# Two-layer network: gated linear recurrence, then latent attention, each with MLP

A Trainium2 kernel in Tile, and a series of changes to it. Each change is traced through the code, then its result is given.

Activations are stored feature-major in three chunks of 384 columns, and most large products split both operands into float32r high and low parts and run three matmuls into one of eight PSUM banks. The weight rows of `STREAM` pass through two `raw` slots and are split into `whi`/`wlo` slots, with `prefetch` and `done` keeping the stream a few pieces ahead of `group`. Many large activations live in `cpool` under the tags `C` (six slots) and `G` (three slots), and intermediate results such as `hid_d`, `xs_d`, `qn_d` and `o_d` pass through DRAM. The MLPs form two of the chunks by sums of quadrants and block products and the third plainly, while most norms are emitted by generators that `tick` and `need` advance. Dependencies and semaphore waits are derived from the traced accesses, and a tile waits for a slot of its tag at its first write.

## The inputs

The reference program's inputs, by name, type and shape:

~~~text
x_prompt: float32 [1, 128, 1024]
x_sample: float32 [1, 1024, 1024]
state_rglru: float32 [1, 1, 2, 1024]
cache_ckv: float32 [1, 1, 128, 256]
cache_kpe: float32 [1, 1, 128, 64]
c: float32 [1, 1024]
c_ctx: float32 [1024]
ada_w: float32 [2, 1024, 6144]
ada_b: float32 [2, 6144]
norm_mix: float32 [2, 1024]
norm_mlp: float32 [2, 1024]
mlp_w1: float32 [2, 1024, 4096]
mlp_w2: float32 [2, 4096, 1024]
rg_w_in: float32 [1, 1024, 2048]
rg_conv_w: float32 [1, 4, 1024]
rg_conv_b: float32 [1, 1024]
rg_wa: float32 [1, 2, 8, 128, 128]
rg_ba: float32 [1, 2, 1024]
rg_wx: float32 [1, 2, 8, 128, 128]
rg_bx: float32 [1, 2, 1024]
rg_lambda: float32 [1, 2, 1024]
rg_w_out: float32 [1, 1024, 1024]
mla_w_dqkv: float32 [1, 1024, 832]
mla_norm_q: float32 [1, 512]
mla_norm_kv: float32 [1, 256]
mla_w_uq: float32 [1, 512, 1536]
mla_w_ukv: float32 [1, 256, 2048]
mla_w_o: float32 [1, 1024, 1024]
final_norm: float32 [1024]
~~~

## The kernel

This version passes the check below. Parts that the changes do not touch are left out, as marked.

~~~python
import numpy as np
import concourse.bass as bass
import concourse.tile as tile
from concourse import bacc, mybir
from concourse.bass_utils import run_bass_kernel_spmd
F32 = mybir.dt.float32
F32R = mybir.dt.float32r
I32 = mybir.dt.int32
AF = mybir.ActivationFunctionType
ALU = mybir.AluOpType
AX = mybir.AxisListType
PSUM = bass.MemoryType.PSUM
D = 1024
NS = 1024
NP = 128
T = NS + NP
NK = NS + 2 * NP
CH = 384
NCH = 3
KT = D // 128
HEADS = 8
EPS = 1e-6
SCALE = float(192 ** -0.5)
VEC = {}
# ... lines 25 to 32 left out
NVEC = _o
def segs(c):
    return [(0, CH, 0)] if c < 2 else [(0, NS - 2 * CH, 0), (NS - 2 * CH, CH, 1)]
RG_Y = (5, 1, 2, 2, 2, 2, 2, 2)
RG_ORDER = [("x", 0), ("x", 1)]
# ... lines 38 to 42 left out
RG_STREAM = list(dict.fromkeys((_k, _n // 2 * 2 if _k == "g" else _n) for _k, _n, *_ in RG_ORDER))
def mlp_rows(p):
    up = [p + m // 4 * 8 + m % 4 for m in range(32) if m % 4 > 1]
    return up + [p + 60 + i for i in range(4)]
_n = len(RG_STREAM)
MLP1_ROW = _n + 97
STREAM = list(range(_n + 8)) + mlp_rows(_n + 8) + list(range(_n + 72, _n + 97)) + mlp_rows(MLP1_ROW)
ADA_ORDER = [(0, 5)] + [(1, _j) for _j in range(6)]
ADA_PE = [(_j, _k) for _j in (2, 3, 4) for _k in range(8)]
class Emit:
# ... lines 53 to 68 left out
    def alloc(self, **kw):
        p = self.tc.alloc_tile_pool(**kw)
        self.opened.append(p)
        return p
    def release(self, *pools):
        for p in pools:
            self.opened.remove(p)
            p.release()
    def prefetch(self, upto):
        nc = self.nc
        if self.wpx is None:
            upto = min(upto, len(RG_STREAM) + 3)
        while self.piece_i < min(upto, self.cap, len(STREAM)):
            raw = self.raw(STREAM[self.piece_i])
            eng = nc.vector if self.piece_i < len(RG_STREAM) else nc.gpsimd
            self.ready.append(self.wsplit(raw, eng))
            self.piece_i += 1
            self.ada_quota += self.ada_rate
            n = int(self.ada_quota)
            self.ada_quota -= n
            self.ada(n)
    def raw(self, row, pool=None, n=2):
        t = (pool or self.wp).tile([128, 1024], F32, tag="raw", name="raw", bufs=n)
        self.nc.sync.dma_start(t, self.I["wts"][row])
        return t
    def wslot(self):
        kind = self.wcycle[self.wi % len(self.wcycle)]
        self.wi += 1
        if kind == "c":
            t = self.cbig(F32R, "wc", "G").rearrange("p a b -> p (a b)")
            return t[:, :1024], t[:, 1024:2048]
        pool, n = {"wp": (self.wp, 3), "x": (self.wpx, 1), "u": (self.upx, 1)}[kind]
        return tuple(pool.tile([128, 1024], F32R, tag=t, name=t, bufs=n) for t in ("whi", "wlo"))
    def wsplit(self, raw, eng, n=1024):
        hi, lo = (t[:, :n] for t in self.wslot())
        self.split(hi, lo, raw, eng)
        return hi, lo
    def piece(self, i):
        self.prefetch(i + 1)
        return self.ready[i]
    def done(self, i, ahead=None):
        self.used.add(i)
        while self.oldest in self.used:
            self.oldest += 1
        self.prefetch(self.oldest + (ahead or (4 if self.wpx else 3)))
    def blk(self, piece, b):
        hi, lo = piece
        return hi[:, b * 128:(b + 1) * 128], lo[:, b * 128:(b + 1) * 128]
    def mm3(self, ps, w, h, first, last, **kw):
        nc = self.nc
        mm = nc.tensor.matmul(ps, lhsT=w[0], rhs=h[0], start=first, stop=False, **kw)
        if first and self.pin:
            self.tc.keep_in_program_order(mm)
        nc.tensor.matmul(ps, lhsT=w[0], rhs=h[1], start=False, stop=False, **kw)
        nc.tensor.matmul(ps, lhsT=w[1], rhs=h[0], start=False, stop=last, **kw)
    def bank(self, n=CH):
        t = self.pp.tile([128, 512], F32, tag="ps", name="ps", bufs=8)
        return t[:, :n]
    def cell(self, dt=F32, tag="cell", n=CH):
        if self.cells is None:
            return self.unit(tag)[:, :n]
        return self.cells.tile([128, n], dt, tag=tag, name=tag, bufs=3 if tag == "acc" else 4)
    def split(self, hi, lo, src, lo_eng=None):
        nc = self.nc
        nc.scalar.copy(out=hi, in_=src)
        (lo_eng or nc.vector).tensor_tensor(out=lo, in0=src, in1=hi.bitcast(F32), op=ALU.subtract)
    def ada_dot(self, w, l, j, k, *conds):
        for cond in conds:
            self.nc.vector.scalar_tensor_tensor(
                out=w if cond else self.junk, in0=w, scalar=1.0, in1=self.cb[cond],
                op0=ALU.mult, op1=ALU.mult, accum_out=self.mod[:, l, j, cond, k:k + 1],
            )
    def ada(self, n):
        for l, j, k in self.ada_jobs[:n]:
            w = self.wp.tile([128, 1024], F32, tag="raw", name="raw", bufs=2)
            n0 = (j * 8 + k) * 128
            self.nc.sync.dma_start(w, self.I["ada_wt"][l, n0:n0 + 128])
            self.ada_dot(w, l, j, k, 0, 1)
            if k == 7:
                self.mod_finish(l, j)
        del self.ada_jobs[:n]
    def ada_until(self, l, j):
        self.ada(sum(job[:2] <= (l, j) for job in self.ada_jobs))
    def ada_mm(self, ps, w, k):
        for i in range(2):
            self.nc.tensor.matmul(
                ps[i][0:2], lhsT=self.cs[:, :, k], rhs=w[:, i * 512:(i + 1) * 512], start=(k == 0), stop=(k == 7)
            )
    def ada_rows(self, ps):
        srow = self.unit("srow")[0:2, :1024]
        for i in range(2):
            self.nc.scalar.copy(out=srow[:, i * 512:(i + 1) * 512], in_=ps[i][0:2])
        return srow
    def ada_cols(self, l, j, srow):
        psm = self.bank(16)
        for k in range(8):
            self.nc.tensor.transpose(
                psm[:, 2 * k:2 * k + 2], srow[:, k * 128:(k + 1) * 128], self.ident[0:2, 0:2]
            )
        self.mod_finish(l, j, psm)
    def ada_late(self):
        for j, srow in self.rows:
            self.ada_cols(0, j, srow)
        self.rows = []
    def ada_pe(self, n):
        self.ada_late()
        for j, k in self.pe_jobs[:n]:
            w = self.rgt.tile([128, 1024], F32, tag="adaw", name="adaw", bufs=2)
# ... lines 177 to 183 left out
    def mod_finish(self, l, j, ps=None):
# ... lines 185 to 187 left out
        for cond in range(2):
# ... lines 189 to 191 left out
            if j in (1, 4):
# ... lines 193 to 195 left out
                )
    def sq_acc(self, st, src, i):
        nc = self.nc
        key = i % 2
        if key not in st:
            a = self.cell(tag="acc")
            nc.scalar.activation(out=a, in_=src, func=AF.Square)
            st[key] = a
        else:
            s = self.cell()
            nc.scalar.activation(out=s, in_=src, func=AF.Square)
            eng = nc.gpsimd if key and i < 6 else nc.vector
            eng.tensor_tensor(out=st[key], in0=st[key], in1=s, op=ALU.add)
    def rstd(self, st, width):
        nc = self.nc
        ps = self.bank(6)
        accs = list(st.values())
        for j in range(3):
            for i, a in enumerate(accs):
                nc.tensor.matmul(
                    ps[:, 2 * j:2 * j + 2], lhsT=a[:, j * 128:(j + 1) * 128], rhs=self.ones,
                    start=(i == 0), stop=(i == len(accs) - 1),
                )
        v = self.small.tile([128, 3], F32, tag="sv", name="sv")
        y = self.small.tile([128, 3], F32, tag="sy", name="sy", bufs=6)
        t = self.small.tile([128, 3], F32, tag="st", name="st")
        nc.vector.tensor_scalar(
            out=v, in0=ps.rearrange("p (j t) -> p j t", t=2)[:, :, 0], scalar1=1.0 / width, scalar2=EPS,
            op0=ALU.mult, op1=ALU.add,
        )
        nc.vector.tensor_scalar(
            out=t.bitcast(I32), in0=v.bitcast(I32), scalar1=1, scalar2=None, op0=ALU.logical_shift_right
        )
        nc.vector.tensor_scalar(
            out=y.bitcast(I32), in0=t.bitcast(I32), scalar1=-1.0, scalar2=float(0x5F3759DF),
            op0=ALU.mult, op1=ALU.add,
        )
        for _ in range(3):
            nc.vector.scalar_tensor_tensor(out=t, in0=y, scalar=-0.5, in1=v, op0=ALU.mult, op1=ALU.mult)
            nc.vector.tensor_tensor(out=t, in0=t, in1=y, op=ALU.mult)
            nc.vector.scalar_tensor_tensor(out=y, in0=t, scalar=1.5, in1=y, op0=ALU.add, op1=ALU.mult)
        return y
    def spread(self, y):
        nc = self.nc
        r = self.bank()
        for j in range(3):
            nc.tensor.transpose(
                r[:, j * 128:(j + 1) * 128], y[:, j:j + 1].to_broadcast([128, 128]), self.ident
            )
        return r
    def norm_mod(self, c, x, st, l, js, hi, lo, keep=False):
        nc = self.nc
        yield 4.0
        y = self.rstd(st, D)
        yield 5.0
        self.modulate(c, x, self.spread(y), l, js, hi, lo, keep=keep)
    def modulate(self, c, x, r, l, js, hi, lo, ks=range(KT), keep=False):
        for k in ks:
            for a, b, cond in segs(c):
                t = self.cell()[:, :b - a]
                sh = self.mod[:, l, js, cond, k:k + 1]
                self.scale_part(t, x[:, k, a:b], r[:, a:b], self.mod[:, l, js + 1, cond, k:k + 1])
                if not (keep and c == 1 and k < 4):
                    self.shift_part(t, hi[:, k, a:b], lo[:, k, a:b], sh)
                if keep and c < 2:
                    self.nc.scalar.activation(out=x[:, k, a:b], in_=t, func=AF.Identity, bias=sh, scale=1.0)
    def scale_part(self, out, x, r, sc):
        self.nc.vector.scalar_tensor_tensor(out=out, in0=x, scalar=sc, in1=r, op0=ALU.mult, op1=ALU.mult)
    def shift_part(self, t, hi, lo, sh):
        nc = self.nc
        nc.scalar.activation(out=hi, in_=t, func=AF.Identity, bias=sh, scale=1.0)
        nc.vector.scalar_tensor_tensor(
            out=lo, in0=t, scalar=sh, in1=hi.bitcast(F32), op0=ALU.add, op1=ALU.subtract
        )
    def cbig(self, dt, name, tag="C"):
        return self.cpool.tile([128, 8, CH], dt, tag=tag, name=name, bufs=6 if tag == "C" else 3)
    def hpair2(self, i):
        return tuple(self.cbig(F32R, n, t) for n, t in zip(("hhi", "hlo"), ("GG", "GC", "CC")[i]))
    def residual(self, c, m, ps, l, j):
        for a, b, cond in segs(c):
            self.nc.vector.scalar_tensor_tensor(
                out=self.X[c][:, m, a:b], in0=ps[:, a:b], scalar=self.mod[:, l, j, cond, m:m + 1],
                in1=self.X[c][:, m, a:b], op0=ALU.mult, op1=ALU.add,
            )
    def group(self, items, rhs, drain, after=None, chunks=range(NCH), last_c=NCH - 1):
        last = {pi: (m, pi) for m, pi, _ in items}
        for c in chunks:
            self.need(c)
            for m, pi, blocks in items:
                p = self.piece(pi)
                ps = self.bank()
                for k, b in enumerate(blocks):
                    self.mm3(ps, self.blk(p, b), rhs(k, c), k == 0, k == len(blocks) - 1)
                drain(m, c, ps)
                if c == last_c and (m, pi) == last[pi]:
                    self.done(pi)
                self.tick(len(blocks) * 0.49)
            if after:
                self.later(c, after(c))
    def later(self, key, gen):
        self.pending.append([0.0, key, gen])
    def tick(self, us):
        for e in list(self.pending):
            e[0] -= us
            if e[0] <= 0:
                self.advance(e)
    def advance(self, e):
        try:
            e[0] = next(e[2])
        except StopIteration:
            self.pending.remove(e)
    def need(self, key):
        for e in [e for e in self.pending if key is None or e[1] == key]:
            while e in self.pending:
                self.advance(e)
    def dense(self, p0, ms, rhs, drain, after=None, **kw):
        self.group([(m, p0 + i, range(8)) for i, m in enumerate(ms)], rhs, drain, after, **kw)
    def prod(self, ps, w, b0, h, n, first=False):
        for k in range(n):
            self.mm3(
                ps, self.blk(w, b0 + k), (h[0][:, k], h[1][:, k]), first and k == 0, k == n - 1,
                skip_group_check=True,
            )
    def sums(self, H):
        nc = self.nc
        q = [self.X[c][:, 4 * i:4 * i + 4] for c in range(2) for i in range(2)]
        a11, a12, a21, a22 = q
        S = [self.cbig(F32R, "S") for _ in range(3)]
        S = [(t[:, 0:4], t[:, 4:8]) for t in S]
        S.insert(2, tuple(t[:, 0:4] for t in H[1]))
        sub = lambda out, x, y, op=ALU.subtract: nc.vector.tensor_tensor(out=out, in0=x, in1=y, op=op)
        sub(a22, a21, a22, ALU.add)
        sub(a21, a11, a21)
        sub(a11, a22, a11)
        sub(a12, a12, a11)
        for i, t in ((1, a11), (0, a22), (2, a21), (3, a12)):
            self.split(*S[i], t)
        self.S = S
    def mlp(self, p0, base, l, H, after_acc, after):
        nc = self.nc
        hid_d = self.hid_d[l]
        up_row = lambda m: base + (m // 4) * 8 + m % 4
        plain = [4 * g + kk for g in range(8) for kk in (2, 3)]
        def put(m, slot, t):
            nc.sync.dma_start(hid_d[m // 4][:, slot, m % 2], t)
        def square(t):
            nc.scalar.activation(out=t, in_=t, func=AF.Square)
        def relu2(t, ps):
            nc.scalar.activation(out=t, in_=ps, func=AF.Relu)
            square(t)
        def drain2(m, c, ps):
            t = self.cell(tag="acc")
            relu2(t, ps)
            put(m, 5, t)
        rhs = lambda k, c: (H[c][0][:, k], H[c][1][:, k])
        def filler(i0, n):
            for i in range(i0, i0 + n, 4):
                self.group([(plain[i + j], p0 + i + j, range(8)) for j in range(4)], rhs, drain2, chunks=[2])
        filler(0, 8)
        for c in range(NCH):
            self.need(c)
        self.release(self.xp)
        self.upx = self.alloc(name="upx", bufs=1, side="right", reuse_waits="tile")
        st = lambda: self.upx.tile([128, CH], F32, tag="st", name="st", bufs=8)
        A11, A12 = (tuple(t[:, 4 * i:4 * i + 4] for t in H[0]) for i in range(2))
        A22 = tuple(t[:, 4:8] for t in H[1])
        C2 = [tuple(t[:, 4 * i:4 * i + 4] for t in H[2]) for i in range(2)]
        S1, S2, S3, S4 = self.S
        leng = nc.vector if l else nc.gpsimd
        add = lambda out, x, y, op=ALU.add: nc.vector.tensor_tensor(out=out, in0=x, in1=y, op=op)
        W = {}
        def prep(p, part):
            if p == 16:
                if part:
                    self.cap = p0 + 8 + part
                    self.prefetch(self.cap)
                return
            m = 4 * (p // 2) + p % 2
            if part == 0:
                r = [self.raw(up_row(i), self.upx, 4) for i in (m, m + 2)]
                W[p] = {"r": r, "R0": self.wsplit(r[0], leng)}
                return
            w = W[p]
            r0, r1 = w["r"]
            a, b = slice(0, 512), slice(512, 1024)
            if part == 1:
# ... lines 382 to 386 left out
            else:
                w["TY"] = self.wsplit(r1, nc.vector)
                w["TX"] = self.wsplit(r0, nc.vector)
        self.wcycle, self.wi = ["wp", "wp", "wp", "x", "u"], 0
        for i in range(3):
            prep(0, i)
        tail = None
        for p in range(16):
            m = 4 * (p // 2) + p % 2
            w = W.pop(p)
            if p == 15:
                self.wcycle, self.wi = ["wp", "wp", "wp", "x"], 0
            A = self.bank()
            self.prod(A, w["R0"], 0, A11, 4, True)
            s1 = self.cell()
            nc.scalar.copy(out=s1, in_=A)
# ... lines 403 to 405 left out
            B = self.bank()
# ... lines 407 to 412 left out
            P = self.bank()
# ... lines 414 to 417 left out
            E = self.bank()
# ... lines 419 to 455 left out
        self.release(self.upx)
        self.xp = self.alloc(name="xp", bufs=3, side="right", reuse_waits="tile")
        self.X = []
        D = {}
# ... lines 460 to 473 left out
        for c in range(NCH):
            x = self.xp.tile([128, 8, CH], F32, tag="X", name="X")
# ... lines 476 to 483 left out
        V = []
# ... lines 485 to 498 left out
        def add_x(c, m, ps):
            self.residual(c, m, ps, l, 5)
        prep_down(7)
        sts_done = []
        for d in range(16):
# ... lines 504 to 506 left out
            for i in range(2):
                n = 2 * d + i
                m = 2 * (n % 4)
                ch.append((V[2 * n], V[2 * n + 1], m, m + 1, {}))
            def step(i, bank, ti, b0, h, out=None, first=False):
                w, m0, m1, bk = ch[i][ti], *ch[i][2:]
                if first:
                    bk[bank] = self.bank()
                self.prod(bk[bank], w, b0, h, 2, first)
                for c, j in out or ():
                    add_x(c, (m0, m1)[j], bk[bank])
# ... lines 518 to 563 left out
        def down2(m, c, ps):
            add_x(c, m, ps)
            after_acc(c, m)
# ... lines 567 to 572 left out
    def load_x(self, src, c, eng=None):
        x = self.xp.tile([128, 8, CH], F32, tag="X", name="X")
        self.tc.keep_in_program_order((eng or self.nc.sync).dma_start(x, src[c]))
        self.X.append(x)
    def run(self, stop=99):
        nc, tc, I, O = self.nc, self.tc, self.I, self.O
        with (
            tc.tile_pool(name="const", bufs=1) as const,
            tc.tile_pool(name="small", bufs=3) as small,
            tc.tile_pool(name="wp", bufs=1) as wp,
            tc.tile_pool(name="pp", bufs=1, space=PSUM) as pp,
        ):
            self.const, self.small, self.wp, self.pp = const, small, wp, pp
            self.vec = const.tile([128, NVEC], F32, name="vec")
            nc.sync.dma_start(self.vec, I["vec"])
            self.ident = const.tile([128, 128], F32, name="ident")
            nc.sync.dma_start(self.ident, I["ident"])
            self.ones = const.tile([128, 2], F32, name="ones")
            nc.vector.memset(self.ones, 1.0)
            self.mod = const.tile([128, 2, 6, 2, 8], F32, name="mod")
            self.xmid = nc.dram_tensor("xmid", [NCH, 128, 8, CH], F32).ap()
            self.xs_d = [nc.dram_tensor(f"xs{i}", [NCH, 128, 8, CH], F32).ap() for i in range(2)]
            self.hid_d = [
                [nc.dram_tensor(f"hid{i}_{g}", [128, 9, 2, CH], F32).ap() for g in range(8)] for i in range(2)
            ]
            self.qn_d = nc.dram_tensor("qn_d", [HEADS, 128, T], F32).ap()
            self.o_d = [nc.dram_tensor(f"o_d{i}", [2, HEADS, 128, n], F32).ap() for i, n in ((0, 512), (1, T - 512))]
            self.qp_d = nc.dram_tensor("qp_d", [HEADS, 128, T], F32).ap()
            cp = self.alloc(name="cpool", bufs=1)
            self.cpool = cp
            self.ada_jobs = [(l, j, k) for l, j in ADA_ORDER for k in range(8)]
            self.first_half(stop)
            if stop >= 3:
                self.mla()
                self.second_half()
            self.release(*reversed(self.opened))
    def v(self, name, i, n=1):
        o = VEC[name][0] + i
        return self.vec[:, o:o + n]
    def first_half(self, stop):
        nc, tc, I = self.nc, self.tc, self.I
        self.rgt = self.alloc(name="rgt", bufs=1, side="right")
        self.cells = None
        self.pe_jobs, self.rows = list(ADA_PE), []
        self.cs = self.rgt.tile([128, 2, 8], F32, name="cs")
        nc.scalar.activation(out=self.cs, in_=self.v("cond", 0, 16), func=AF.Silu)
        xs, sts = [], [{} for _ in range(NCH)]
        H = []
        def load_x0(c):
            x = self.cbig(F32, "x0", "G")
            nc.sync.dma_start(x, I["xt"][c])
            xs.append(x)
        def square(c, ks=range(KT)):
            for k in ks:
                self.sq_acc(sts[c], xs[c][:, k], k)
        def hpair():
            H.append((self.cbig(F32R, "hhi"), self.cbig(F32R, "hlo")))
        load_x0(0)
        self.cb = [self.unit("cb")[:, :1024] for _ in range(2)]
        for i in range(2):
            nc.sync.dma_start(self.cb[i], I["crow"][:, i].to_broadcast([128, 1024]))
            nc.scalar.activation(out=self.cb[i], in_=self.cb[i], func=AF.Silu)
        self.junk = self.unit("junk")[:, :1024]
        square(0)
        y = self.rstd(sts[0], D)
        ps = [self.bank(512) for _ in range(2)]
        for k in range(8):
            w = self.unit("ada")[:, :1024]
            nc.sync.dma_start(w, I["ada_n"][1, k * 128:(k + 1) * 128])
            self.ada_mm(ps, w, k)
            w = self.unit("adat")[:, :1024]
            nc.sync.dma_start(w, I["ada_wt"][0, k * 128:(k + 1) * 128])
            self.ada_dot(w, 0, 0, k, 0, 1)
            if k == 4:
                r = self.spread(y)
        self.prefetch(2)
        load_x0(1)
        load_x0(2)
        self.ada_cols(0, 1, self.ada_rows(ps))
        self.mod_finish(0, 0)
        hpair()
        for k in range(KT):
            self.modulate(0, xs[0], r, 0, 0, *H[0], ks=[k])
            if k >= 4:
                square(1, [k - 4])
        self.prefetch(3)
        square(1, range(4, 8))
        square(2)
        hpair()
        hpair()
        gens = [None] + [self.norm_mod(c, xs[c], sts[c], 0, 0, *H[c]) for c in (1, 2)]
        for g in gens[1:]:
            next(g)
        self.rglru(H, gens)
        self.rg_out(H, stop)
    def rg_consts(self):
        nc = self.nc
        lam = self.v("lam", 0, 16)
        sc = [self.rgt.tile([128, 16], F32, name=f"sp{i}") for i in range(4)]
# ... lines 672 to 689 left out
        hb = self.rgt.tile([128, 32], F32, name="hb")
        nc.vector.tensor_scalar(out=hb, in0=self.v("ba", 0, 32), scalar1=0.5, scalar2=None, op0=ALU.mult)
        fin = self.rgt.tile([128, 2, 8], F32, name="fin")
        self.m4, self.p2, self.hb = m4, p2, hb
        self.fin = fin
    def unit(self, tag="u", dt=F32):
        return self.rgt.tile([128, T], dt, tag="u", name=tag, bufs=12)
    def rglru(self, H, gens):
# ... lines 698 to 701 left out
        def copy_raw(n, c, ps):
            cs = slice(c * CH, (c + 1) * CH)
            raw, xf = raws[n]
            nc.scalar.copy(out=raw[:, cs], in_=ps)
            nc.scalar.activation(
                out=xf[:, cs], in_=ps, func=AF.Identity, scale=self.v("conv_w", 8 + n), bias=self.v("conv_b", n)
            )
# ... lines 709 to 720 left out
        def conv_split(n):
            hi, lo = self.unit("xfh", F32R), self.unit("xfl", F32R)
            self.split(hi, lo, xparts[n][0])
            xparts[n] += [hi, lo]
        def gates(n, pi, mid):
            xf, xhi, xlo = xparts.pop(n)
            p = self.piece(pi)
# ... lines 728 to 776 left out
        def finish(n, c, eng):
            eng.tensor_tensor(
                out=hs[c][:, n], in0=hs[c][:, n], in1=states[n][:, c * CH:(c + 1) * CH], op=ALU.mult
            )
        def yb_drain(n, c, ps):
            nc.scalar.activation(out=hs[c][:, n], in_=ps, func=AF.Gelu_apprx_tanh)
        pos = {w: i for i, w in enumerate(RG_STREAM)}
        def xb(n):
            raws[n] = self.unit("raw_x"), self.unit("xf")
            self.group([(n, pos["x", n], range(8))], rhs, copy_raw)
            conv(n)
        for n in range(2):
            raws[n] = self.unit("raw_x"), self.unit("xf")
        for c in range(NCH):
            ps = [self.bank() for _ in range(2)]
            for k in range(8):
                for n in range(2):
                    self.mm3(ps[n], self.blk(self.piece(n), k), rhs(k, c), k == 0, k == 7)
                if c < 2 and k == 6:
                    next(gens[c + 1])
            for n in range(2):
                copy_raw(n, c, ps[n])
            hs[c] = self.cbig(F32, "hs", "G")
            ps = self.bank()
            for k in range(8):
                self.mm3(ps, self.blk(self.piece(2), k), rhs(k, c), k == 0, k == 7)
                if c < 2 and k == 4:
                    next(gens[c + 1], None)
            yb_drain(0, c, ps)
# ... lines 806 to 812 left out
        for kind, n, *c in RG_ORDER[5:-6]:
            if kind == "x":
                xb(n)
            elif kind == "y":
                self.group([(n, pos["y", n], range(8))], rhs, yb_drain, chunks=c)
                have.append((n, *c))
            else:
                gates(n, pos["g", n // 2 * 2], lambda: conv_split(n + 1) if 2 <= n + 1 < 8 else None)
# ... lines 821 to 825 left out
        for c in range(NCH):
            self.group([(n, pos["y", n], range(8)) for n in (6, 7)], rhs, yb_drain, chunks=[c])
            self.ada_late()
            for m in (6, 7):
                finish(m, c, nc.vector)
            hi, lo = self.cbig(F32R, "zhi"), self.cbig(F32R, "zlo")
            for n in range(8):
                self.split(hi[:, n], lo[:, n], hs[c][:, n])
            self.Z.append((hi, lo))
    def rg_out(self, H, stop):
        nc, I, O = self.nc, self.I, self.O
        hs = self.hs
        nc.sync.dma_start(O["fin"], self.fin)
        self.release(*reversed(self.opened[1:]))
        self.wpx = self.alloc(name="wpx", bufs=1, side="right", reuse_waits="tile")
        self.cells = self.alloc(name="cells1", bufs=3, side="right", reuse_waits="tile")
        cbp = self.alloc(name="cb2", bufs=1, side="right", reuse_waits="tile")
        self.xp = self.alloc(name="xp", bufs=3, side="right", reuse_waits="tile")
        cb = cbp.tile([128, 2, 1024], F32, name="cb")
        nc.sync.dma_start(cb, I["crow"].to_broadcast([128, 2, 1024]))
        nc.scalar.activation(out=cb, in_=cb, func=AF.Silu)
        self.cb = [cb[:, i] for i in range(2)]
        self.junk = cbp.tile([128, 1024], mybir.dt.bfloat16, name="junk")
        pi = len(RG_STREAM)
        self.wcycle, self.wi = ["wp", "wp", "wp", "x"], self.piece_i - pi
        self.prefetch(pi + 4)
        self.X = []
        for c in range(NCH):
            self.load_x(I["xt"], c)
        H2 = self.out_proj(pi, self.Z, 0, 2)
        pi += 8
        if stop == 1:
            self.need(None)
            for c in range(NCH):
                nc.sync.dma_start(O["yt"][c], self.X[c])
            return
        sts = [{} for _ in range(NCH)]
        self.H3 = []
        def after(c):
            hi, lo = self.hpair2(c)
            nc.sync.dma_start(self.xmid[c], self.X[c])
            self.H3.append((hi, lo))
            yield from self.norm_mod(c, self.X[c], sts[c], 1, 0, hi, lo)
        self.pi = self.mlp(pi, pi, 0, H2, lambda c, m: self.sq_acc(sts[c], self.X[c][:, m], m), after)
        self.cbp = cbp
        if stop == 2:
# ... lines 872 to 874 left out
    def out_proj(self, pi, Z, l, j):
        sts = [{} for _ in range(NCH)]
        H2 = {}
        self.cap = pi + 16
        def drain(m, c, ps):
            self.residual(c, m, ps, l, j)
            for i in range(m + 1) if m == 4 and c < 2 else [m] if m > 4 or c == 2 else []:
                self.sq_acc(sts[c], self.X[c][:, i], i)
            if l == 0 and m < 4 and c > 0:
                self.ada(1)
        def after(c):
            hi, lo = H2[c] = self.hpair2((2, 0, 1).index(c))
            self.nc.sync.dma_start(self.xs_d[l][c], self.X[c])
            yield from self.norm_mod(c, self.X[c], sts[c], l, j + 1, hi, lo, keep=True)
            if c == 1:
                self.sums(H2)
        rhs = lambda k, c: (Z[c][0][:, k], Z[c][1][:, k])
        self.dense(pi, range(4), rhs, drain)
        self.dense(pi + 4, range(4, 8), rhs, drain, after, chunks=(2, 0, 1), last_c=1)
        return H2
    def swap_pairs(self, dst, src, n):
        nc = self.nc
        nc.sync.dma_start(dst[0:128:2, :n], src[1:128:2, :n])
        nc.sync.dma_start(dst[1:128:2, :n], src[0:128:2, :n])
    def rope(self, src, c, n):
# ... lines 900 to 902 left out
        yield 3.0
        cs = slice(c * CH, c * CH + n)
        for x, y in ((src[:, :n], self.cos), (sw, self.sin)):
            nc.gpsimd.tensor_tensor(out=x, in0=x, in1=y[:, cs], op=ALU.mult)
        yield 2.0
        nc.vector.tensor_tensor(out=src[:, :n], in0=src[:, :n], in1=sw, op=ALU.add)
    def mla(self):
        nc, tc, I, O = self.nc, self.tc, self.I, self.O
        self.ada_rate = 0.0
        H, pi = self.H3, self.pi
        raw = [self.cbig(F32, "raw_p") for _ in range(NCH)]
        stq = [{} for _ in range(NCH)]
        stk = [{} for _ in range(NCH)]
        cq, yq = [], {}
        def drain(m, c, ps):
            nc.scalar.copy(out=raw[c][:, m], in_=ps)
            if m < 4:
                self.sq_acc(stq[c], raw[c][:, m], m)
            elif m < 6:
                self.sq_acc(stk[c], raw[c][:, m], m)
        def rq(c):
            yield 2.9
            yq[c] = self.rstd(stq[c], 512)
        def norm_q(c, r):
            o = self.cbig(F32R, "cq", "G")
            for k in range(4):
                t = self.cell()
                nc.vector.scalar_tensor_tensor(
                    out=t, in0=raw[c][:, k], scalar=self.v("nq", k), in1=r, op0=ALU.mult, op1=ALU.mult
                )
                self.split(o[:, k], o[:, 4 + k], t)
            cq.append(o)
        def norm(c):
            yield 1.0
            y = self.rstd(stk[c], 256)
            norm_q(c, self.spread(yq[c]))
            self.later("kv", norm_kv(c, y))
        def norm_kv(c, y):
            yield 5.5
            r = self.spread(y)
            n = CH if c < 2 else NS - 2 * CH
            pr = slice(NS + NP, NK)
            for k in range(2):
                t = self.cell()
                nc.vector.scalar_tensor_tensor(
                    out=t, in0=raw[c][:, 4 + k], scalar=self.v("nkv", k), in1=r,
                    op0=ALU.mult, op1=ALU.mult,
                )
                cs = slice(c * CH, c * CH + n)
                self.split(ckv[0][:, k, cs], ckv[1][:, k, cs], t[:, :n])
                if c == 2:
                    nc.sync.dma_start(O["ckv_o"][k * 128:(k + 1) * 128], t[:, n:])
                    self.split(ckv[0][:, k, pr], ckv[1][:, k, pr], t[:, n:])
            src = raw[c][:, 6]
            yield from self.rope(src, c, n)
            cs = slice(c * CH, c * CH + n)
# ... lines 959 to 964 left out
        self.release(self.xp, self.cbp)
        keep = self.alloc(name="keep", bufs=1, side="right", reuse_waits="tile")
        ckv = [keep.tile([128, 2, NK], F32R, name=f"ckv{i}") for i in range(2)]
        kpe = [keep.tile([128, NK], F32R, name=f"kpe{i}") for i in range(2)]
        tab = self.alloc(name="tab", bufs=1, side="right", reuse_waits="tile")
        self.cos = tab.tile([128, NS], F32, name="cos")
        self.sin = tab.tile([128, NS], F32, name="sin")
# ... lines 972 to 985 left out
        def qdrain(m, c, ps):
            if m < 4:
                qpe(m, c, ps)
            else:
                qnope(m - 4, c, ps)
# ... lines 991 to 1008 left out
        def qnope(h, c, ps):
            cs = slice(c * CH, (c + 1) * CH)
            if h == 0:
                qt[c] = self.cbig(F32, "qn")
            nc.vector.tensor_copy(out=qt[c][:, h], in_=ps)
            if h % 4 == 3:
                nc.sync.dma_start(
                    self.qn_d[h - 3:h + 1, :, cs].rearrange("h p t -> p h t"), qt[c][:, h - 3:h + 1]
                )
# ... lines 1018 to 1028 left out
    def attention(self, p0, ckv, kpe):
        nc = self.nc
        pools = [self.alloc(name=n, bufs=1, reuse_waits="tile") for n in ("q0", "att", "k0", "attv", "qraw")]
        q0, at, k0, av, self.qraw = pools
        Q, K, V = {}, {}, {}
        def load_q(h):
            hi, lo, pe = ((at if h % 2 else q0).tile([128, T], F32R, tag="q", name="q", bufs=3) for _ in range(3))
            raw = self.qraw.tile([128, T], F32, name="qraw")
            nc.sync.dma_start(raw, self.qn_d[h])
            nc.sync.dma_start(pe.bitcast(F32), self.qp_d[h])
            Q[h] = hi, lo, pe
            return lambda cs: self.split(hi[:, cs], lo[:, cs], raw[:, cs])
        def gen_k(h):
            pool, n = (at, 2 * NK) if h % 2 else (k0, 8 * CH)
            kt = pool.tile([128, n], F32R, tag="k", name="k")
# ... lines 1044 to 1054 left out
        def gen_v(g):
            hi, lo = (pool.tile([128, 10, 256], F32R, tag="v", name="v") for pool in (at, av))
# ... lines 1057 to 1068 left out
        def scores(h, i):
# ... lines 1070 to 1074 left out
            mx = at.tile([128, 3], F32, tag="mx", name="mx", bufs=4)
            banks = []
            def part(a, b, j):
                ps = self.bank(b - a)
                nc.tensor.matmul(ps, lhsT=qh, rhs=kh[:, a:b], start=True, stop=False)
                nc.tensor.matmul(ps, lhsT=qh, rhs=kl[:, a:b], start=False, stop=False)
                nc.tensor.matmul(ps, lhsT=ql, rhs=kh[:, a:b], start=False, stop=False)
                nc.tensor.matmul(ps, lhsT=qp, rhs=kpe[0][:, a:b], start=False, stop=False)
                nc.tensor.matmul(ps, lhsT=qp, rhs=kpe[1][:, a:b], start=False, stop=True)
                nc.vector.tensor_reduce(out=mx[:, j:j + 1], in_=ps, axis=AX.X, op=ALU.max)
                banks.append(ps)
            def soft():
                nm = at.tile([128, 2], F32, tag="nm", name="nm", bufs=4)
# ... lines 1088 to 1093 left out
                p = at.tile([128, T], F32, tag="p", name="p", bufs=3)
                sm = at.tile([128, 3], F32, tag="sm", name="sm", bufs=4)
# ... lines 1096 to 1101 left out
                rs = at.tile([128, 2], F32, tag="rs", name="rs", bufs=4)
# ... lines 1103 to 1112 left out
        def scale_rows(key):
            if key in pend:
                p, r = pend.pop(key)
                nc.scalar.activation(out=p, in_=p, func=AF.Copy, scale=r)
        def trans(h, i):
# ... lines 1118 to 1120 left out
            def part(t):
                p = P[h, i]
                nk = 3 if i < 8 else 1
                if (g, t) not in PT:
                    PT[g, t] = [at.tile([128, 3, 256], F32R, tag="pt", name="pt", bufs=10) for _ in range(2)]
# ... lines 1126 to 1135 left out
        def pv(h, g):
# ... lines 1137 to 1141 left out
            def part(t):
# ... lines 1143 to 1152 left out
                if t == nt - 1:
                    hi, lo = (at.tile([128, 256], F32R, tag="o", name="o", bufs=5)[:, :n] for _ in range(2))
# ... lines 1155 to 1171 left out
        for s in range(len(steps) + 4):
            sc, soft, tr, norm = [], [], [], []
            if s < len(steps):
# ... lines 1175 to 1183 left out
                for t in steps[s]:
                    x, y = scores(*t)
                    sc += x
                    soft.append(y)
            if 1 <= s <= len(steps):
                norm = [lambda t=t: scale_rows(t) for t in steps[s - 1]]
# ... lines 1190 to 1199 left out
            for f in soft:
                f()
            if s < len(steps) and steps[s][-1][1] == 3 and steps[s][-1][0] in (2, 4, 6):
                gen_v(steps[s][-1][0] // 2)
            if tr:
                for h, i in steps[s - 2]:
                    if i % 2 == 1 or i == 8:
                        pvq += pv(h, i // 2)
        while pvq:
            pvq.pop(0)()
        self.release(*reversed(pools))
    def second_half(self):
        nc, O = self.nc, self.O
        self.cpool = self.alloc(name="cpool2", bufs=1, reuse_waits="tile")
        self.xp = self.alloc(name="xp2", bufs=3, side="right", reuse_waits="tile")
        Z, self.X = [], []
        for c in range(NCH):
            z = [self.cbig(F32R, "oz") for _ in range(2)]
            eng = nc.sync if c else nc.gpsimd
            for h in (slice(0, 7), slice(7, 8)) if c == 0 else (slice(0, 8),):
                for i, t in enumerate(z):
                    for j, a, b in ((0, c * CH, min(512, c * CH + CH)), (1, max(512, c * CH), c * CH + CH)):
                        if a < b:
                            o = j * 512
                            self.tc.keep_in_program_order(eng.dma_start(
                                t[:, h, a - c * CH:b - c * CH].bitcast(F32),
                                self.o_d[j][i, h, :, a - o:b - o].rearrange("h p t -> p h t"),
                            ))
            Z.append(z)
            if c:
                self.load_x(self.xmid, c - 1)
        self.load_x(self.xmid, 2)
        self.pin = True
        H2 = self.out_proj(self.pi, Z, 1, 2)
        self.pin = False
        sts = [{} for _ in range(NCH)]
        def after(c):
            yield 2.9
            y = self.rstd(sts[c], D)
            yield 2.9
            r = self.spread(y)
            for k in range(KT):
                nc.vector.scalar_tensor_tensor(
                    out=self.X[c][:, k], in0=self.X[c][:, k], scalar=self.v("final", k), in1=r,
                    op0=ALU.mult, op1=ALU.mult,
                )
                if k % 2 == 1:
                    nc.sync.dma_start(O["yt"][c, :, k - 1:k + 1], self.X[c][:, k - 1:k + 1])
        self.mlp(self.pi + 8, MLP1_ROW, 1, H2, lambda c, m: self.sq_acc(sts[c], self.X[c][:, m], m), after)
        self.need(None)
def pieces_k8(w):
    m = w.shape[1] // 128
    return w.reshape(8, 128, m, 128).transpose(2, 1, 0, 3).reshape(m, 128, 1024)
def pieces_k4(w):
    m = w.shape[1] // 256
    return w.reshape(4, 128, m, 2, 128).transpose(2, 1, 3, 0, 4).reshape(m, 128, 1024)
# ... lines 1256 to 1264 left out
    def mlp(l):
        up = pieces_k8(a["mlp_w1"][l]).reshape(8, 4, 128, 1024)
        dn = np.stack([pieces_k4(a["mlp_w2"][l][i * 512:(i + 1) * 512]) for i in range(8)])
        return np.concatenate([up, dn], axis=1).reshape(64, 128, 1024)
# ... lines 1269 to 1281 left out
def cols(v):
    v = np.asarray(v, np.float32).reshape(-1, 128)
    return v.T
def rope_tables():
    row = np.repeat(np.arange(NS // 64, dtype=np.float32), 64)
    col = np.tile(np.arange(64, dtype=np.float32), NS // 64)
    inv = (np.float32(10000.0) ** (-np.arange(0, 32, 2, dtype=np.float32) / np.float32(32))).astype(np.float32)
    ang = np.concatenate([row[:, None] * inv, col[:, None] * inv], axis=-1).astype(np.float32)
    cos = np.repeat(np.cos(ang).astype(np.float32), 2, axis=1).T
    sin = np.repeat(np.sin(ang).astype(np.float32), 2, axis=1).T.copy()
    sin[0::2] *= -1
    return np.concatenate([cos, cos], axis=0), np.concatenate([sin, sin], axis=0)
def chunked(xt):
    return np.ascontiguousarray(xt.reshape(8, 128, NCH, CH).transpose(2, 1, 0, 3))
# ... lines 1296 to 1318 left out
OUTS = {"yt": (NCH, 128, 8, CH), "fin": (128, 2, 8), "ckv_o": (256, NP), "kpe_o": (64, NP)}
def host_outputs(r):
    y = r["yt"].transpose(2, 1, 0, 3).reshape(D, T).T
    fin = r["fin"].transpose(1, 2, 0).reshape(1, 1, 2, D)
    return (
        np.ascontiguousarray(y[NS:])[None],
        np.ascontiguousarray(y[:NS])[None],
        np.ascontiguousarray(fin),
        np.ascontiguousarray(r["ckv_o"].T)[None, None],
        np.ascontiguousarray(r["kpe_o"].T)[None, None],
    )
def build(nc, arrays):
    ins = {k: nc.dram_tensor(k, v.shape, mybir.dt.from_np(v.dtype), kind="ExternalInput").ap()
           for k, v in arrays.items()}
    outs = {k: nc.dram_tensor(k, s, F32, kind="ExternalOutput").ap() for k, s in OUTS.items()}
    with tile.TileContext(nc, schedule_with_timeline_sim=True) as tc:
        Emit(nc, tc, ins, outs).run()
def kernel(**inputs):
    a = {k: np.asarray(v) for k, v in inputs.items()}
    arrays = host_inputs(a)
    nc = bacc.Bacc("TRN2", target_bir_lowering=False, num_devices=1)
    build(nc, arrays)
    r = run_bass_kernel_spmd(nc, [arrays], core_ids=[0])
    return host_outputs(r.results[0])
~~~

## The check

Each version is built for the chip and then run in the instruction-level simulator with its race detector on. The run must end, and the outputs must be finite and agree with the reference within bounds. A version can fail by a data race (a PSUM bank conflict among them), a semaphore race, a deadlock, NaN or inf, wrong values, a read of memory that it has not written, or a refusal by the build. The simulator fills memory that was never written with NaN and refuses most reads of bytes that still belong to an earlier tile. Tile gives a tile its slot at its first write; tiles of one tag take their slots in the order in which the code first writes them, while other ready work may be reordered; a deadlock over slots is found when the kernel is built.

## Change 1, to the kernel above

~~~diff
--- before.py
+++ after.py
@@ -347,8 +347,13 @@
             t = self.cell(tag="acc")
             relu2(t, ps)
             put(m, 5, t)
+            if bring2:
+                bring2[0](plain.index(m) - 8)
         rhs = lambda k, c: (H[c][0][:, k], H[c][1][:, k])
-        def filler(i0, n):
+        bring2 = []
+        def filler(i0, n, f=None):
+            if f:
+                bring2.append(f)
             for i in range(i0, i0 + n, 4):
                 self.group([(plain[i + j], p0 + i + j, range(8)) for j in range(4)], rhs, drain2, chunks=[2])
         filler(0, 8)
@@ -372,7 +377,7 @@
                 return
             m = 4 * (p // 2) + p % 2
             if part == 0:
-                r = [self.raw(up_row(i), self.upx, 4) for i in (m, m + 2)]
+                r = [self.raw(up_row(i), *((self.upx, 4) if p else ())) for i in (m, m + 2)]
                 W[p] = {"r": r, "R0": self.wsplit(r[0], leng)}
                 return
             w = W[p]
~~~

The change takes `prep(0, 0)`'s two raw rows from `self.wp` instead of `self.upx`, and gives `filler` an optional callback that `drain2` calls through `bring2`. Two things are to be checked: whether the two `raw` slots of `wp` can hold both rows until their last split in `prep(0, 2)`, and whether `drain2` calls `bring2[0]` only after a callback has been stored and with a valid index.

`mlp` runs `for i in range(3): prep(0, i)` after `filler(0, 8)`. `prep(0, 0)` now calls `self.raw` with its defaults, pool `self.wp` and `n=2`, for rows `m` and `m + 2`: two tiles for two slots. Earlier `raw` tiles of `wp` have their last readers before this in the code: `prefetch` splits each row right after loading it, and `ada` reads each of its tiles in the `ada_dot` that follows the load. `out_proj` set `self.cap = pi + 16`, which is `p0 + 8` here, so the stream brings no row into `wp` until `prep(16, part)` raises the cap. `r0, r1 = w["r"]` hands on the same two tiles, `prep(0, 2)` splits `r1` and then `r0`, and the rows of later `p` go to `upx`. Both slots are kept as long as needed and then given back.

`bring2 = []` runs before `filler(0, 8)`, hence before any `drain2`. The old `filler` had two parameters, so its callers pass two and `f` stays `None`. `if bring2:` is false, and neither `bring2[0]` nor `plain.index(m) - 8` is evaluated.

Verdict: it passes the check.

Result: the version passed the check.

## Change 2, to the kernel above

~~~diff
--- before.py
+++ after.py
@@ -796,7 +796,7 @@
                     next(gens[c + 1])
             for n in range(2):
                 copy_raw(n, c, ps[n])
-            hs[c] = self.cbig(F32, "hs", "G")
+            hs[c] = self.cbig(F32, "hs")
             ps = self.bank()
             for k in range(8):
                 self.mm3(ps, self.blk(self.piece(2), k), rhs(k, c), k == 0, k == 7)
@@ -862,7 +862,7 @@
         sts = [{} for _ in range(NCH)]
         self.H3 = []
         def after(c):
-            hi, lo = self.hpair2(c)
+            hi, lo = self.cbig(F32R, "hhi"), self.cbig(F32R, "hlo")
             nc.sync.dma_start(self.xmid[c], self.X[c])
             self.H3.append((hi, lo))
             yield from self.norm_mod(c, self.X[c], sts[c], 1, 0, hi, lo)
@@ -1331,7 +1331,7 @@
     ins = {k: nc.dram_tensor(k, v.shape, mybir.dt.from_np(v.dtype), kind="ExternalInput").ap()
            for k, v in arrays.items()}
     outs = {k: nc.dram_tensor(k, s, F32, kind="ExternalOutput").ap() for k, s in OUTS.items()}
-    with tile.TileContext(nc, schedule_with_timeline_sim=True) as tc:
+    with tile.TileContext(nc) as tc:
         Emit(nc, tc, ins, outs).run()
 def kernel(**inputs):
     a = {k: np.asarray(v) for k, v in inputs.items()}
~~~

The change moves `hs` and the `H3` pairs made in `rg_out`'s `after` to tag `C`, and drops `schedule_with_timeline_sim=True`. Two things are to be checked: whether the six `C` slots suffice for the `H` pairs and `hs` while `rglru` still reads both, and whether `mla`'s `raw_p` tiles can get `C` slots while the `H3` pairs still have readers.

`cbig` gives tag `C` six slots. In code order its first writes are `H[0]`'s pair by `modulate(0, ...)`, `H[1]`'s pair by `next(gens[c + 1], None)` at `c` = 0, `hs[0]` by `yb_drain(0, c, ps)`, and then `H[2]`'s `hhi` and `hlo` by the same `next` at `c` = 1. That `hlo` is the seventh tile. The last loop of `rglru` still reads `H[0]` and `H[1]` for `y` 6 and 7 and splits `hs[0]`, so no slot is free.

Those readers cannot come forward. Their pieces need `whi` slots of `wp`, three in all, held by pieces 0, 1 and 2. These are read again at `c` = 2 with `rhs(k, c)`, whose low half is the waiting `hlo`. So `hlo` waits for the `y` groups, they for a `whi` slot, and that slot for `hlo`.

`raw_p` would meet six `H3` tiles in `C` only in `mla`. Its tiles follow this `hlo` in the tag's order, so the circle above is met first.

Verdict: it deadlocks.

Result: the version deadlocked.

~~~text
DeadlockException: Deadlock detected!
Tile whi_724 (needed by I-726, InstTensorCopy from kernel.py::133) is waiting for a slot of tag 'whi' (without tag= or offset=, a tile's tag is its name) of pool 'wp' (bufs=3); all of that tag's slots are held by whi_207, whi_213, whi_285.
Tile adaw_950 (needed by I-951, InstDMACopy from kernel.py::177) is waiting for a slot of tag 'adaw' (without tag= or offset=, a tile's tag is its name) of pool 'rgt' (bufs=2); all of that tag's slots are held by adaw_940, adaw_946.
Tile raw_734 (needed by I-735, InstDMACopy from kernel.py::92) is waiting for a slot of tag 'raw' (without tag= or offset=, a tile's tag is its name) of pool 'wp' (bufs=2); all of that tag's slots are held by raw_722, raw_728.
[cut]
~~~

## Change 3, to the kernel above

~~~diff
--- before.py
+++ after.py
@@ -878,12 +878,12 @@
         self.cap = pi + 16
         def drain(m, c, ps):
             self.residual(c, m, ps, l, j)
-            for i in range(m + 1) if m == 4 and c < 2 else [m] if m > 4 or c == 2 else []:
-                self.sq_acc(sts[c], self.X[c][:, i], i)
+            self.sq_acc(sts[c], self.X[c][:, m], m)
             if l == 0 and m < 4 and c > 0:
                 self.ada(1)
         def after(c):
-            hi, lo = H2[c] = self.hpair2((2, 0, 1).index(c))
+            hi, lo = self.cbig(F32R, "hhi"), self.cbig(F32R, "hlo")
+            H2[c] = (hi, lo)
             self.nc.sync.dma_start(self.xs_d[l][c], self.X[c])
             yield from self.norm_mod(c, self.X[c], sts[c], l, j + 1, hi, lo, keep=True)
             if c == 1:
@@ -1331,7 +1331,7 @@
     ins = {k: nc.dram_tensor(k, v.shape, mybir.dt.from_np(v.dtype), kind="ExternalInput").ap()
            for k, v in arrays.items()}
     outs = {k: nc.dram_tensor(k, s, F32, kind="ExternalOutput").ap() for k, s in OUTS.items()}
-    with tile.TileContext(nc, schedule_with_timeline_sim=True) as tc:
+    with tile.TileContext(nc) as tc:
         Emit(nc, tc, ins, outs).run()
 def kernel(**inputs):
     a = {k: np.asarray(v) for k, v in inputs.items()}
~~~

The change squares each row in `out_proj`'s `drain` at once, takes the `H2` pairs from tag `C`, and drops `schedule_with_timeline_sim=True`. Two things are to be checked: whether the three `acc` slots and four `cell` slots let all three chunks' sums reach `rstd`, and whether `sums` can get three `C` slots for `S` while the `H2` pairs are still to be read.

`sq_acc` opens one `acc` tile per row parity, and `cell` gives that tag three slots. The first `dense` now runs it for rows 0 to 3 of every chunk: chunk 0 takes two slots, chunk 1's even sum the third, and chunk 1's odd sum is a fourth tile. Chunk 0's sums are released by `rstd`, which `after(0)` emits behind rows 4 to 7 of the second `dense`.

That `dense` runs chunks `(2, 0, 1)`. Each further row is squared into a `cell`, four slots, and added to its sum. Row 3 of chunk 1 and rows 2, 3 and 4 of chunk 2 belong to sums not yet written, because `acc` tiles come in code order; their four cells stay held. Row 5 of chunk 2 needs a fifth, and chunk 0's row 4 stands behind it. So the odd sum waits for chunk 0's `rstd`, that for chunk 0's cells, those for the four held, and these for the odd sum.

`sums` would also want three `C` slots beside six `H2` tiles. That second fault lies at the end of `after(1)`, so it is met later.

Verdict: it deadlocks.

Result: the version deadlocked.

~~~text
DeadlockException: Deadlock detected!
Tile acc_3140 (needed by I-3141, InstActivation from kernel.py::202) is waiting for a slot of tag 'acc' (without tag= or offset=, a tile's tag is its name) of pool 'cells1' (bufs=3); all of that tag's slots are held by acc_2994, acc_3022, acc_3108.
Tile raw_3803 (needed by I-3804, InstDMACopy from kernel.py::92) is waiting for a slot of tag 'raw' (without tag= or offset=, a tile's tag is its name) of pool 'wp' (bufs=2); all of that tag's slots are held by raw_3662, raw_3768.
Tile whi_3664 (needed by I-3666, InstTensorCopy from kernel.py::133) is waiting for a slot of tag 'whi' (without tag= or offset=, a tile's tag is its name) of pool 'wp' (bufs=3); all of that tag's slots are held by whi_3247, whi_3286, whi_3326.
[cut]
~~~

## Change 4, to the kernel above

~~~diff
--- before.py
+++ after.py
@@ -1331,7 +1331,7 @@
     ins = {k: nc.dram_tensor(k, v.shape, mybir.dt.from_np(v.dtype), kind="ExternalInput").ap()
            for k, v in arrays.items()}
     outs = {k: nc.dram_tensor(k, s, F32, kind="ExternalOutput").ap() for k, s in OUTS.items()}
-    with tile.TileContext(nc, schedule_with_timeline_sim=True) as tc:
+    with tile.TileContext(nc) as tc:
         Emit(nc, tc, ins, outs).run()
 def kernel(**inputs):
     a = {k: np.asarray(v) for k, v in inputs.items()}
~~~

The change builds the `TileContext` without `schedule_with_timeline_sim=True` and leaves the emitted instructions as they are. Two things are to be checked: whether every tag's tiles, such as those of `cpool` and `wp`, can get their slots in the order the scheduler now chooses, and whether reads of `hid_d`, `xs_d`, `qn_d` and `o_d` still wait for the writes that fill them.

`cbig` gives `C` six slots and `G` three. In code order three `x0` tiles fill `G` and three `H` pairs fill `C`; `hs[c]` is first written after `x0[c]`'s `modulate`, and each `Z` pair after its chunk's last `y` group. `hpair2` then takes three tiles of each tag for `H2`, leaving three of `C` for `S`. In `wp`, `done` runs three pieces ahead, four once `wpx` adds a slot. The scheduler cannot upset this: one tag's tiles are first written in code order, so a free slot has one candidate and a runnable instruction stays runnable. Since the kernel above finishes with these slots, every such order finishes.

A store such as `put`'s into `hid_d` and a later load of the same bytes are joined by an edge recorded when the instructions are traced, before an order is chosen; waits are placed from those edges afterwards. The Trainium skill's page on DMA says that queue position does not order two such transfers and the completion semaphore does. The stores into `xs_d`, `qn_d` and `o_d` get their edges the same way.

Verdict: it passes the check.

Result: the version passed the check.

## Change 5, on top of change 4

~~~diff
--- before.py
+++ after.py
@@ -883,7 +883,8 @@
             if l == 0 and m < 4 and c > 0:
                 self.ada(1)
         def after(c):
-            hi, lo = H2[c] = self.hpair2((2, 0, 1).index(c))
+            hi, lo = self.cbig(F32R, "hhi"), self.cbig(F32R, "hlo")
+            H2[c] = (hi, lo)
             self.nc.sync.dma_start(self.xs_d[l][c], self.X[c])
             yield from self.norm_mod(c, self.X[c], sts[c], l, j + 1, hi, lo, keep=True)
             if c == 1:
@@ -924,7 +925,7 @@
             yield 2.9
             yq[c] = self.rstd(stq[c], 512)
         def norm_q(c, r):
-            o = self.cbig(F32R, "cq", "G")
+            o = self.cbig(F32R, "cq")
             for k in range(4):
                 t = self.cell()
                 nc.vector.scalar_tensor_tensor(
@@ -1210,7 +1211,7 @@
         self.release(*reversed(pools))
     def second_half(self):
         nc, O = self.nc, self.O
-        self.cpool = self.alloc(name="cpool2", bufs=1, reuse_waits="tile")
+        self.cpool = self.alloc(name="cpool2", bufs=9, reuse_waits="tile")
         self.xp = self.alloc(name="xp2", bufs=3, side="right", reuse_waits="tile")
         Z, self.X = [], []
         for c in range(NCH):
~~~

The change takes `out_proj`'s `H2` pairs and `norm_q`'s `cq` tiles from tag `C`, and gives `cpool2` a default of nine buffers. Two things are to be checked: whether `sums` can get three `C` slots for `S` under `cbig`'s own `bufs` while the `H2` pairs have readers left, and whether `cq` can get `C` slots beside `raw_p` and `H3`.

`cbig` passes `bufs=6` for tag `C`, so the nine given to `cpool2` reaches no `C` tile, and layer 0 uses `cpool`. `after` now takes three `H2` pairs, six `C` tiles. At `c == 1` `sums` adds three `S` tiles, its fourth operand lying in `H[1]`: nine tiles for six slots. The first `S` split, from `a11`, finds every slot held by `H2`.

Those pairs have readers left. `mlp` cuts `A11` and `A12` from `H[0]`, `A22` from `H[1]` and `C2` from `H[2]` for its loop over 16 `p`, and that loop works through `upx`, opened where `xp` was. Four `raw` of 4 KB, `whi` and `wlo` of 4 KB and eight `st` of 1.5 KB make 36 KB, exactly three `X` tiles of 12 KB. `X[0]` and `X[1]` are still unread by the `S` splits. So `S` waits for `H2`, `H2` for the loop, the loop for `upx`, `upx` for `X`, and `X` for `S`.

The `cq` tiles follow `S` in the order of tag `C`, so this stop comes before them.

Verdict: it deadlocks.

Result: the version deadlocked.

~~~text
DeadlockException: Deadlock detected!
Tile S_4141 (needed by I-4147, InstTensorCopy from kernel.py::133) is waiting for a slot of tag 'C' of pool 'cpool' (bufs=6); all of that tag's slots are held by hhi_3511, hhi_3736, hhi_3945, hlo_3512, hlo_3737, hlo_3946.
Tile raw_7190 (needed by I-7191, InstDMACopy from kernel.py::145) is waiting for a slot of tag 'raw' (without tag= or offset=, a tile's tag is its name) of pool 'wp' (bufs=2); all of that tag's slots are held by raw_7144, raw_7184.
If the tiles on a line above must be live at the same time, raise bufs= for their tag or give some of them another tag.
  line 1341, in kernel: build(nc, arrays)
  line 1335, in build: with tile.TileContext(nc) as tc:
~~~

## Change 6, on top of change 4

~~~diff
--- before.py
+++ after.py
@@ -95,7 +95,7 @@
         kind = self.wcycle[self.wi % len(self.wcycle)]
         self.wi += 1
         if kind == "c":
-            t = self.cbig(F32R, "wc", "G").rearrange("p a b -> p (a b)")
+            t = self.cbig(F32R, "wc").rearrange("p a b -> p (a b)")
             return t[:, :1024], t[:, 1024:2048]
         pool, n = {"wp": (self.wp, 3), "x": (self.wpx, 1), "u": (self.upx, 1)}[kind]
         return tuple(pool.tile([128, 1024], F32R, tag=t, name=t, bufs=n) for t in ("whi", "wlo"))
@@ -114,13 +114,13 @@
     def blk(self, piece, b):
         hi, lo = piece
         return hi[:, b * 128:(b + 1) * 128], lo[:, b * 128:(b + 1) * 128]
-    def mm3(self, ps, w, h, first, last, **kw):
-        nc = self.nc
-        mm = nc.tensor.matmul(ps, lhsT=w[0], rhs=h[0], start=first, stop=False, **kw)
+    def mm3(self, ps, w, h, first, last):
+        nc = self.nc
+        mm = nc.tensor.matmul(ps, lhsT=w[0], rhs=h[0], start=first, stop=False)
         if first and self.pin:
             self.tc.keep_in_program_order(mm)
-        nc.tensor.matmul(ps, lhsT=w[0], rhs=h[1], start=False, stop=False, **kw)
-        nc.tensor.matmul(ps, lhsT=w[1], rhs=h[0], start=False, stop=last, **kw)
+        nc.tensor.matmul(ps, lhsT=w[0], rhs=h[1], start=False, stop=False)
+        nc.tensor.matmul(ps, lhsT=w[1], rhs=h[0], start=False, stop=last)
     def bank(self, n=CH):
         t = self.pp.tile([128, 512], F32, tag="ps", name="ps", bufs=8)
         return t[:, :n]
@@ -267,10 +267,8 @@
         nc.vector.scalar_tensor_tensor(
             out=lo, in0=t, scalar=sh, in1=hi.bitcast(F32), op0=ALU.add, op1=ALU.subtract
         )
-    def cbig(self, dt, name, tag="C"):
-        return self.cpool.tile([128, 8, CH], dt, tag=tag, name=name, bufs=6 if tag == "C" else 3)
-    def hpair2(self, i):
-        return tuple(self.cbig(F32R, n, t) for n, t in zip(("hhi", "hlo"), ("GG", "GC", "CC")[i]))
+    def cbig(self, dt, name):
+        return self.cpool.tile([128, 8, CH], dt, tag="C", name=name)
     def residual(self, c, m, ps, l, j):
         for a, b, cond in segs(c):
             self.nc.vector.scalar_tensor_tensor(
@@ -312,10 +310,7 @@
         self.group([(m, p0 + i, range(8)) for i, m in enumerate(ms)], rhs, drain, after, **kw)
     def prod(self, ps, w, b0, h, n, first=False):
         for k in range(n):
-            self.mm3(
-                ps, self.blk(w, b0 + k), (h[0][:, k], h[1][:, k]), first and k == 0, k == n - 1,
-                skip_group_check=True,
-            )
+            self.mm3(ps, self.blk(w, b0 + k), (h[0][:, k], h[1][:, k]), first and k == 0, k == n - 1)
     def sums(self, H):
         nc = self.nc
         q = [self.X[c][:, 4 * i:4 * i + 4] for c in range(2) for i in range(2)]
@@ -598,7 +593,7 @@
             self.qn_d = nc.dram_tensor("qn_d", [HEADS, 128, T], F32).ap()
             self.o_d = [nc.dram_tensor(f"o_d{i}", [2, HEADS, 128, n], F32).ap() for i, n in ((0, 512), (1, T - 512))]
             self.qp_d = nc.dram_tensor("qp_d", [HEADS, 128, T], F32).ap()
-            cp = self.alloc(name="cpool", bufs=1)
+            cp = self.alloc(name="cpool", bufs=9)
             self.cpool = cp
             self.ada_jobs = [(l, j, k) for l, j in ADA_ORDER for k in range(8)]
             self.first_half(stop)
@@ -619,7 +614,7 @@
         xs, sts = [], [{} for _ in range(NCH)]
         H = []
         def load_x0(c):
-            x = self.cbig(F32, "x0", "G")
+            x = self.cbig(F32, "x0")
             nc.sync.dma_start(x, I["xt"][c])
             xs.append(x)
         def square(c, ks=range(KT)):
@@ -796,7 +791,7 @@
                     next(gens[c + 1])
             for n in range(2):
                 copy_raw(n, c, ps[n])
-            hs[c] = self.cbig(F32, "hs", "G")
+            hs[c] = self.cbig(F32, "hs")
             ps = self.bank()
             for k in range(8):
                 self.mm3(ps, self.blk(self.piece(2), k), rhs(k, c), k == 0, k == 7)
@@ -847,7 +842,7 @@
         self.cb = [cb[:, i] for i in range(2)]
         self.junk = cbp.tile([128, 1024], mybir.dt.bfloat16, name="junk")
         pi = len(RG_STREAM)
-        self.wcycle, self.wi = ["wp", "wp", "wp", "x"], self.piece_i - pi
+        self.wcycle, self.wi = ["wp", "wp", "wp", "x"], 0
         self.prefetch(pi + 4)
         self.X = []
         for c in range(NCH):
@@ -862,7 +857,7 @@
         sts = [{} for _ in range(NCH)]
         self.H3 = []
         def after(c):
-            hi, lo = self.hpair2(c)
+            hi, lo = self.cbig(F32R, "hhi"), self.cbig(F32R, "hlo")
             nc.sync.dma_start(self.xmid[c], self.X[c])
             self.H3.append((hi, lo))
             yield from self.norm_mod(c, self.X[c], sts[c], 1, 0, hi, lo)
@@ -878,12 +873,12 @@
         self.cap = pi + 16
         def drain(m, c, ps):
             self.residual(c, m, ps, l, j)
-            for i in range(m + 1) if m == 4 and c < 2 else [m] if m > 4 or c == 2 else []:
-                self.sq_acc(sts[c], self.X[c][:, i], i)
+            self.sq_acc(sts[c], self.X[c][:, m], m)
             if l == 0 and m < 4 and c > 0:
                 self.ada(1)
         def after(c):
-            hi, lo = H2[c] = self.hpair2((2, 0, 1).index(c))
+            hi, lo = self.cbig(F32R, "hhi"), self.cbig(F32R, "hlo")
+            H2[c] = (hi, lo)
             self.nc.sync.dma_start(self.xs_d[l][c], self.X[c])
             yield from self.norm_mod(c, self.X[c], sts[c], l, j + 1, hi, lo, keep=True)
             if c == 1:
@@ -924,7 +919,7 @@
             yield 2.9
             yq[c] = self.rstd(stq[c], 512)
         def norm_q(c, r):
-            o = self.cbig(F32R, "cq", "G")
+            o = self.cbig(F32R, "cq")
             for k in range(4):
                 t = self.cell()
                 nc.vector.scalar_tensor_tensor(
@@ -1210,7 +1205,7 @@
         self.release(*reversed(pools))
     def second_half(self):
         nc, O = self.nc, self.O
-        self.cpool = self.alloc(name="cpool2", bufs=1, reuse_waits="tile")
+        self.cpool = self.alloc(name="cpool2", bufs=9, reuse_waits="tile")
         self.xp = self.alloc(name="xp2", bufs=3, side="right", reuse_waits="tile")
         Z, self.X = [], []
         for c in range(NCH):
~~~

The change merges `C` and `G` into one nine-slot tag, drops `skip_group_check=True` from `prod`, starts `rg_out`'s `wi` at zero, and squares every row at once in `out_proj`'s `drain`. Two things are to be checked: whether repeated `prod` calls into one bank are accepted as accumulation groups, and whether the `acc` and `cell` slots let all three chunks' sums reach `rstd`.

`prod` sets start on `first and k == 0` and stop at the end of every call. The Trainium skill's PSUM page says that a matmul without the start flag adds where the bits are set and that the last flag has no effect, so on the chip later calls add on. The printed calls stand in `mlp`, behind `out_proj`.

`acc` has three slots, while `drain` now opens two sums per chunk in the first `dense`, six in all. Row 1 of chunk 1 would need a fourth: a fault, but one behind chunk 0, which does not finish.

While `wpx` is `None`, `prefetch` runs to `len(RG_STREAM) + 3`, so pieces `pi` to `pi + 2` hold the three `whi` slots of `wp`. With `wi` at 0, `self.prefetch(pi + 4)` sends piece `pi + 3` to `wp` instead of `x`, a fourth `whi`. A slot comes free when chunk 2, the `last_c`, has read its piece. Row 3 of chunk 0 reads piece `pi + 3`, and its bank precedes all banks of chunks 1 and 2 in tag `ps`. The `whi` waits for chunk 2, chunk 2 for that bank, and the bank for the `whi`.

Verdict: it deadlocks.

Result: the version deadlocked.

~~~text
DeadlockException: Deadlock detected!
Tile whi_2958 (needed by I-2960, InstTensorCopy from kernel.py::133) is waiting for a slot of tag 'whi' (without tag= or offset=, a tile's tag is its name) of pool 'wp' (bufs=3); all of that tag's slots are held by whi_2651, whi_2882, whi_2914.
Tile raw_3280 (needed by I-3281, InstDMACopy from kernel.py::145) is waiting for a slot of tag 'raw' (without tag= or offset=, a tile's tag is its name) of pool 'wp' (bufs=2); all of that tag's slots are held by raw_2956, raw_3245.
If the tiles on a line above must be live at the same time, raise bufs= for their tag or give some of them another tag.
  line 1335, in kernel: build(nc, arrays)
  line 1329, in build: with tile.TileContext(nc) as tc:
~~~
